# A change to a kernel

A Trainium2 kernel in raw Bass. Each change is traced through the code before it is run; then its result is given, and at the end why.

## The inputs

From the reference program:

~~~python
D_MODEL = 1024
BATCH = 1
SEQ = 256
DEPTH = 2
N_MIXERS = 2
N_CONV_LAYERS = (DEPTH + 1) // 2
N_ATTN_LAYERS = DEPTH // 2
D_FF = 2816
CONV_WIDTH = 31
N_HEADS = 16
HEAD_DIM = D_MODEL // N_HEADS
D_ATTN = N_HEADS * HEAD_DIM
BLOCK_Q = 128
RMS_EPS = 1e-6
LN_EPS = 1e-5
_first_inputs = first_inputs
_narrow_inputs = first_inputs
DEPTH_2 = 1
MLA_HEADS = 8
MLA_NOPE = 128
MLA_ROPE = 64
MLA_V = 128
Q_LORA = 384
KV_LORA = 256
MOBA_HEADS = 8
MOBA_HD = 128
MOBA_BLOCK = 256
MOBA_TOPK = 3
MOBA_QCHUNK = 32
Q_BLOCK = 128
CONV_W = 3
ROPE_THETA = 10000.0
EPS = 1e-6
NEG = -1e30
N_BRANCH = 2
OFF_QLAT = 0
OFF_KVLAT = OFF_QLAT + Q_LORA
OFF_KPE = OFF_KVLAT + KV_LORA
OFF_MOBA = OFF_KPE + MLA_ROPE
OFF_GATE = OFF_MOBA + 3 * MOBA_HEADS * MOBA_HD
IN_COLS = OFF_GATE + N_BRANCH * D_MODEL
F32 = jnp.float32
DEPTH_3 = 1
ATT_HEADS = 8
ATT_HEAD_DIM = 64
ATT_QK_WIDTH = ATT_HEADS * 2 * ATT_HEAD_DIM
ATT_V_WIDTH = ATT_HEADS * 2 * ATT_HEAD_DIM
SSD_EXPAND = 2
SSD_HEAD_DIM = 64
def setup_inputs(seed=0):
    out = dict(first_inputs(seed))
    for name, value in second_inputs(seed + 1).items():
        if name != "x":
            out[name + "_2"] = value
    for name, value in third_inputs(seed + 2).items():
        if name != "x":
            out[name + "_3"] = value
    return out
def setup_inputs(seed=0):
    import zlib
    import numpy as np
    out = dict(_drawn_inputs(seed))
    spreads = {}
    factors = {'attn_norm_2': 8.0,
     'b_gate_2': 8.0,
     'q_norm_2': 8.0,
     'w_uq_2': 8.0,
     'kv_norm_2': 8.0,
     'w_o_mla_2': 2.685,
     'w_o_moba_2': 2.929,
     'ffn_norm_2': 8.0,
     'conv_b_2': 8.0,
     'conv_b_3': 3.359,
     'ssd_norm_w_3': 3.728,
     'lambda_q1_3': 3.079,
     'lambda_k1_3': 3.336,
     'lambda_q2_3': 3.204,
     'lambda_k2_3': 5.418,
     'subln_w_3': 8.0,
     'norm_ffn_w_3': 2.777,
     'b_group_router_3': 5.216,
     'b_expert_router_3': 8.0,
     'final_norm_w_3': 2.75}
    for name, (base, spread) in spreads.items():
        noise = np.random.default_rng([zlib.crc32(name.encode()), seed]).standard_normal(out[name].shape)
        drawn = base * np.exp(spread * noise) if base else spread * noise
        out[name] = jnp.asarray(drawn.astype(out[name].dtype))
    for name, factor in factors.items():
        out[name] = (out[name] * factor).astype(out[name].dtype)
    return out
~~~

## The kernel

This version passes the check below. Parts that the changes do not touch are left out, as marked.

~~~python
from contextlib import ExitStack
import numpy as np
import concourse.bass as bass
from concourse import mybir
P = 128
T = 2
S = T * P
DM = 1024
KC = DM // P
FF = 2816
FC = FF // P
NSLOT = 4
# ... lines 13 to 89 left out
        self.eng, self.sem = eng, sem
# ... lines 91 to 95 left out
        sem = done if done is not None else self.sem
# ... lines 97 to 104 left out
    def mark(self, ins):
        ins.then_inc(self.sem, 1)
        self.count[self.sem.name] = self.count.get(self.sem.name, 0) + 1
    def settle(self):
        self.eng.wait_ge(self.sem, self.count[self.sem.name])
# ... lines 110 to 112 left out
        _, per, k = self.loop
# ... lines 114 to 122 left out
        self.hR = sb("hR", [P, KC, S])
        self.hT = sb("hT", [P, KC, S])
        self.rstd = sb("rstd", [P, S])
        self.both = sb("both", [P, 2 * S])
# ... lines 127 to 129 left out
        self.big = sb("big", [P, 24, S])
# ... lines 131 to 135 left out
        self.wk = sb("wk", [P, 9216])
        self.ss = sb("ss", [P, 16])
        self.bank = ps("bank", [P, 8, 512])
        self.w_loaded = [self.sem(f"w_loaded{i}") for i in range(NSLOT)]
        self.w_used = self.sem("w_used")
# ... lines 141 to 155 left out
    def sem(self, name):
        return self.ctx.enter_context(self.nc.semaphore(name))
# ... lines 158 to 160 left out
    def p(self, name, n, k=1):
        a = PARAM[name] + n
        return self.par[:, a:a + k]
# ... lines 164 to 170 left out
    def slot(self, slot, off, a, b):
        return self.ring[:, slot, off:off + a * b].rearrange("p (a b) -> p a b", a=a)
def rows_of(w, c0, n, k0=0, k=None):
# ... lines 174 to 176 left out
    TOTAL = {}
    UNITS = 0
    KIND = None
# ... lines 180 to 182 left out
    def banks_left(self, pe):
        pass
# ... lines 185 to 190 left out
    def name_sems(self, sem):
        pass
# ... lines 193 to 199 left out
    def at(self, sem, value):
        return value + self.base[sem.name]
    def slot_of(self, j):
        return (self.u0 + j) % NSLOT
    def loaded(self, j):
        return self.k.w_loaded[self.slot_of(j)]
    def loads(self, j, i=0):
        return (i + (self.u0 + j) // NSLOT + 1) * UNIT_INC
    def freed(self, j, i=0):
        return i * NSLOT + self.u0 + j + 1
    def used(self, j):
        return j + self.u0 + NSLOT + 1
    def sp(self, sp):
        pass
    def pe(self, pe):
        pass
# ... lines 216 to 223 left out
    def name_sems(self, sem):
        self.turned = sem("turned")
        self.ones_loaded = sem("ones_loaded")
# ... lines 227 to 261 left out
def pair(ap):
    return ap.rearrange("p (a n) -> p a n", a=2)
def over(row, n):
    return row.rearrange("p (a n) -> p a n", a=1).to_broadcast([P, n, S])
# ... lines 266 to 273 left out
    KIND = "Norm"
    TOTAL = {"h_ready": 4, "sq_ready": 4, "acc_ready": 1, "sum_ready": 1, "mean_ready": 1, "root_ready": 1, "rstd_ready": 1}
# ... lines 276 to 280 left out
        self.mean_ready = sem("mean_ready")
        self.root_ready = sem("root_ready")
        self.rstd_ready = sem("rstd_ready")
        self.t_ready = sem("t_ready")
        self.col_ready = sem("col_ready")
    def __init__(self, k, name, gain, scaled=False, column=False):
        self.TOTAL = {**self.TOTAL, "t_ready": 4 * scaled, "col_ready": int(column)}
        super().__init__(k, name)
        self.gain, self.scaled, self.fence = gain, scaled, False
# ... lines 290 to 313 left out
        acc = self.sq(0)
# ... lines 315 to 332 left out
    def h_waits(self, pe, c):
        if c % 2 == 0:
            pe.wait_ge(self.h_ready, self.at(self.h_ready, c // 2 + 1))
# ... lines 336 to 345 left out
    def sum(self, pe):
        k, nc = self.k, self.k.nc
        pe.wait_ge(self.acc_ready, self.at(self.acc_ready, 1))
        for c in range(2):
            last = nc.tensor.matmul(k.bank[:, 4, 0:S], k.c("ones"), self.sq(0)[:, c, :], start=c == 0, stop=c == 1)
        last.then_inc(self.sum_ready, 1)
class FinalThenNorm(Norm):
    TOTAL = {"h_ready": 4, "sq_ready": 8, "acc_ready": 1, "sum_ready": 1, "mean_ready": 1, "root_ready": 1, "rstd_ready": 1}
# ... lines 354 to 382 left out
        second, first = k.both[:, 0:S], k.both[:, S:2 * S]
# ... lines 384 to 391 left out
        second, first = k.both[:, 0:S], k.both[:, S:2 * S]
# ... lines 393 to 400 left out
    def sum(self, pe):
        k, nc = self.k, self.k.nc
        pe.wait_ge(self.acc_ready, self.at(self.acc_ready, 1))
        for bank, of in ((5, self.fsq(0)), (4, self.sq(0))):
            for c in range(2):
                last = nc.tensor.matmul(k.bank[:, bank, 0:S], k.c("ones"), of[:, c, :], start=c == 0, stop=c == 1)
        last.then_inc(self.sum_ready, 1)
class TokenNorm(Norm):
    TOTAL = {"h_ready": 4, "sq_ready": 4, "acc_ready": 1, "sum_ready": 1, "mean_ready": 1, "root_ready": 1, "rstd_ready": 1}
    def name_sems(self, sem):
        super().name_sems(sem)
        self.turned = sem("turned")
        self.xn_ready = sem("xn_ready")
# ... lines 414 to 465 left out
    KIND, TOTAL = "Rms", {"squared": 4, "var_ready": 2, "root_ready": 2}
    fence = False
    def name_sems(self, sem):
        self.squared = sem("squared")
        self.var_ready = sem("var_ready")
        self.root_ready = sem("root_ready")
        self.stored = sem("stored")
        self.scaled = sem("scaled")
# ... lines 474 to 476 left out
    def quarter(self, ap, n):
        return ap[:, n // 2, (n % 2) * 512:(n % 2 + 1) * 512]
    def act(self, act, chain):
        k, nc = self.k, self.k.nc
        rounds, per = self.experts.last, 4 * self.experts.PAIRS
# ... lines 482 to 521 left out
class GatedUp(Stage):
    UNITS = FC // 2
    TOTAL = {"up_ready": FC // 2, "scaled": FC, "gate_ready": FC, "hid_done": FC}
    fence = False
    def name_sems(self, sem):
        self.up_ready = sem("up_ready")
        self.scaled = sem("scaled")
        self.gate_ready = sem("gate_ready")
        self.hid_done = sem("hid_done")
    def __init__(self, k, name, norm, w):
        super().__init__(k, name)
        self.norm, self.w = norm, w
    def hid_chunk(self, n):
        return self.hid_done, self.at(self.hid_done, n + 1)
    def sp(self, sp):
        for j in range(self.UNITS):
            slot = self.slot_of(j)
            parts = [(self.k.slot(slot, 0, KC, 512)[:, :, h * 256:(h + 1) * 256], rows_of(self.w, j * 256 + h * FF, 256))
# ... lines 540 to 545 left out
        norm = self.norm
# ... lines 547 to 562 left out
    def multiplied(self, eng, n):
        if n % 2:
            eng.wait_ge(self.k.w_used, self.used(n // 2))
        else:
            eng.wait_ge(self.up_ready, self.at(self.up_ready, n // 2 + 1))
    def t(self, n):
        a = (n % 4) * 2 * S
        return pair(self.k.wk[:, a:a + 2 * S])
    def act(self, act, chain):
        k, nc = self.k, self.k.nc
        for n in range(FC):
            act.wait_ge(self.scaled, self.at(self.scaled, n + 1))
            gate = self.t(n)[:, 0, :]
            nc.scalar.activation(gate, gate, ACT.Silu).then_inc(self.gate_ready, 1)
    def dve(self, dve, chain):
        k, nc = self.k, self.k.nc
        norm = self.norm
        def unit(n):
            dve.wait_ge(self.gate_ready, self.at(self.gate_ready, n + 1))
            nc.vector.tensor_tensor(k.big[:, n, :], self.t(n)[:, 0, :], self.t(n)[:, 1, :], ALU.mult).then_inc(self.hid_done, 1)
# ... lines 583 to 590 left out
class SevenUp(GatedUp):
    KIND = "Seven"
    TOTAL = {**GatedUp.TOTAL, "combined": FC // 2, "turns": 1, "p1_taken": FC}
    SW, WORK = 3072, 6144
    late = 0
    P1, P2, P6, P5, P7, P3, P4 = 0, 1, 2, 4, 5, 6, 7
    def name_sems(self, sem):
        super().name_sems(sem)
        self.combined = sem("combined")
        self.turns = sem("turns")
        self.p1_taken = sem("p1_taken")
    def quarter(self, j, half, up):
        return self.k.slot(self.slot_of(j), 0, KC, 512)[:, 4 * half:4 * half + 4, up * 256:(up + 1) * 256]
    def s(self, j, n):
        a = (j % 2) * self.SW + (n if n < 3 else 2) * 1024
        return self.quarter(j, 0, 1) if n == 2 else self.k.wk[:, a:a + 1024].rearrange("p (c n) -> p c n", c=4)
    def b(self, half, t):
        return self.k.hR[:, 4 * half:4 * half + 4, t * P:(t + 1) * P]
    def turn(self, n):
        k = self.k
        rows = (k.drow, k.wrow, None, k.both)[n]
        return self.b(0, 1) if n == 2 else rows[:, :].rearrange("p (c n) -> p c n", c=4)
    def factors(self, j):
        a, b = self.quarter, self.b
        return {self.P1: (a(j, 0, 0), b(0, 0)), self.P2: (a(j, 1, 0), b(1, 0)), self.P3: (self.s(j, 3), b(1, 1)),
                self.P4: (a(j, 1, 1), self.turn(3)), self.P5: (self.s(j, 0), self.turn(0)),
                self.P6: (self.s(j, 1), self.turn(1)), self.P7: (self.s(j, 2), self.turn(2))}
    def blocks(self, n, a, k):
        o = self.WORK + (n % 3) * 7 * P
        return self.k.wk[:, o + a * P:o + (a + k) * P].rearrange("p (b n) -> p b n", b=k)
    def product(self, n, p, k=1):
        return self.k.bank[:, 2 * (n % 4) + p // 4, (p % 4) * P:(p % 4 + k) * P].rearrange("p (b n) -> p b n", b=k)
    def t(self, n):
        return pair(self.k.wk[:, self.WORK + (n % 3) * 7 * P:self.WORK + (n % 3) * 7 * P + 2 * S])
    def banks_left(self, pe):
        pe.wait_ge(self.scaled, self.at(self.scaled, FC - 2))
    def pe(self, pe):
        k, nc, norm = self.k, self.k.nc, self.norm
# ... lines 629 to 638 left out
        for j in range(self.UNITS):
# ... lines 640 to 661 left out
            for m in range(2):
# ... lines 663 to 665 left out
                if n == 2:
                    pe.wait_ge(norm.mean_ready, norm.at(norm.mean_ready, 1))
                products(n, raw + made).then_inc(k.w_used if m else self.up_ready, 1)
    def act(self, act, chain):
        nc = self.k.nc
        def take_p1(n):
            self.multiplied(act, n)
            nc.scalar.activation(self.blocks(n, 5, 1), self.product(n, self.P1), ACT.Copy).then_inc(self.p1_taken, 1)
        take_p1(0)
        for n in range(FC):
            if n + 1 < FC:
                take_p1(n + 1)
            act.wait_ge(self.scaled, self.at(self.scaled, n + 1))
            gate = self.t(n)[:, 0, :]
            nc.scalar.activation(gate, gate, ACT.Silu).then_inc(self.gate_ready, 1)
    def combine(self, dve, chain, j):
        v, a = self.k.nc.vector, self.quarter
        dve.wait_ge(self.loaded(j), self.loads(j))
        if j >= 2:
            dve.wait_ge(self.k.w_used, self.used(j - 2))
# ... lines 686 to 700 left out
    def dve(self, dve, chain):
        k, v = self.k, self.k.nc.vector
        def twice(ap):
            return ap.to_broadcast([P, 2, P])
        def unit(n):
            dve.wait_ge(self.gate_ready, self.at(self.gate_ready, n + 1))
            v.tensor_tensor(k.big[:, n, :], self.t(n)[:, 0, :], self.t(n)[:, 1, :], ALU.mult).then_inc(self.hid_done, 1)
        dve.wait_ge(self.norm.rstd_ready, self.norm.at(self.norm.rstd_ready, 1))
        for n in range(FC):
            dve.wait_ge(self.p1_taken, self.at(self.p1_taken, n + 1))
            chain(v.tensor_tensor(self.blocks(n, 0, 5)[:, 0:5:4, :], twice(self.blocks(n, 5, 1)), self.product(n, self.P2, 2), ALU.add))
            chain(v.tensor_tensor(self.blocks(n, 5, 2), twice(self.blocks(n, 4, 1)), self.product(n, self.P5, 2), ALU.add))
            chain.mark(v.tensor_tensor(self.blocks(n, 1, 2), self.blocks(n, 5, 2), self.product(n, self.P3, 2), ALU.add))
            chain(v.tensor_tensor(self.blocks(n, 3, 1), self.blocks(n, 6, 1), self.product(n, self.P5), ALU.add))
            v.tensor_tensor(self.t(n), self.t(n), over(k.rstd[:, :], 2), ALU.mult).then_inc(self.scaled, 1)
            if n:
                unit(n - 1)
            if n % 2:
                j = n // 2 + 2
                if j < self.UNITS:
                    self.combine(dve, chain, j)
# ... lines 722 to 782 stand in the diff
    def name_sems(self, sem):
        self.out_ready = sem("out_ready")
    def __init__(self, k, name, src, chunks, w, scale=1.0, bias=None, by=None, banks=(4, 5, 6, 7), begun=False):
        self.banks, self.begun = banks, begun
        self.UNITS = -(-chunks // 4)
        super().__init__(k, name)
        self.src, self.chunks, self.w, self.scale, self.bias, self.by = src, chunks, w, scale, bias, by
        self.x0 = 4 * k.x_turn
        k.x_turn += 1
    def sp(self, sp):
        for j in range(self.UNITS):
            n = min(4, self.chunks - 4 * j)
            sp.wait_ge(self.k.w_used, self.freed(j))
            sp.dma_start(self.k.slot(self.slot_of(j), 0, n, DM), rows_of(self.w, 0, DM, 4 * j, n)).then_inc(self.loaded(j), UNIT_INC)
    def one(self, j, c, o):
# ... lines 798 to 800 left out
        return k.nc.tensor.matmul(k.bank[:, self.banks[o // 2], (o % 2) * S:(o % 2 + 1) * S], w[:, c, o * P:(o + 1) * P],
                                  self.src[:, n, :], start=n == 0 and o % 2 == 0, stop=n == self.chunks - 1,
                                  skip_group_check=True)
    def begin(self, pe, b):
        pe.wait_ge(self.loaded(0), self.loads(0))
# ... lines 806 to 808 left out
    def pe(self, pe):
# ... lines 810 to 813 left out
        for j in range(end):
            pe.wait_ge(self.loaded(j), self.loads(j))
            for c in range(4):
                if self.by:
                    pe.wait_ge(*self.by.hid_chunk(4 * j + c))
# ... lines 819 to 821 left out
        pe.wait_ge(self.loaded(end), self.loads(end))
        left = self.chunks - 4 * end
        if self.by:
            pe.wait_ge(*self.by.hid_chunk(self.chunks - 1))
# ... lines 826 to 848 left out
class SevenDown(Project):
    UNITS = 6
    KIND = "Seven"
    TOTAL = {"up_ready": 6, "combined": 6, "p1_taken": 1}
    WORK = 6144
    P1, P6, P5, P7, P3, P2, P4 = ORDER = range(7)
    BANK = (4, 5, 6, 7, 1, 0, 3)
    def __init__(self, k, name, src, w, scale, by):
        super().__init__(k, name, src, FC, w, scale, by=by)
    def name_sems(self, sem):
        self.out_ready = sem("up_ready")
        self.made = sem("combined")
        self.p1_taken = sem("p1_taken")
# ... lines 862 to 870 left out
    def quarter(self, j, half, upper):
        return self.k.slot(self.slot_of(j), half * 2048, self.n(j), DM)[:, :, upper * 512:(upper + 1) * 512]
    def s(self, j, n):
        if n == 2:
            return self.quarter(j, 0, 1)
        size = self.n(j) * 512
        a = ((j + 1) % 2 * 3072 if j < self.UNITS - 1 else self.WORK) + min(n, 2) * size
        return self.k.wk[:, a:a + size].rearrange("p (i n) -> p i n", i=self.n(j))
    def b(self, j, half, t):
        a = half * (FC // 2) + 2 * j
        return self.src[:, a:a + self.n(j), t * P:(t + 1) * P]
    def turn(self, j, n):
        if n == 2:
            return self.b(j, 0, 1)
        if j == self.UNITS - 1:
            return (self.k.drow, self.k.wrow, None, self.k.both)[n][:, 0:P].rearrange("p (i n) -> p i n", i=1)
        return self.k.hT[:, 4 * (1 - j % 2) + min(n, 2), :].rearrange("p (i n) -> p i n", i=2)
    def factors(self, j, p):
        a, b = self.quarter, self.b
        return ((a(j, 0, 0), b(j, 0, 0)), (self.s(j, 1), self.turn(j, 1)), (self.s(j, 0), self.turn(j, 0)),
                (self.s(j, 2), self.turn(j, 2)), (self.s(j, 3), b(j, 1, 1)), (a(j, 1, 0), b(j, 1, 0)),
                (a(j, 1, 1), self.turn(j, 3)))[p]
    def product(self, j, p):
        k = self.k
        a, b = self.factors(j, p)
        for i in range(self.n(j)):
            for m in range(4):
                last = k.nc.tensor.matmul(k.bank[:, self.BANK[p], m * P:(m + 1) * P], a[:, i, m * P:(m + 1) * P], b[:, i, :],
                                          start=j + i + m == 0, stop=j == self.UNITS - 1, skip_group_check=True)
        return last
# ... lines 901 to 923 left out
    def prepare(self, dve, chain, j):
# ... lines 925 to 937 left out
    def sum(self, n):
        a = self.WORK + 1536 + n * 512
        return self.k.wk[:, a:a + 512].rearrange("p (c n) -> p c n", c=4)
# ... lines 941 to 944 left out
        self.k.nc.scalar.activation(self.sum(0), self.out(self.P1), ACT.Copy, scale=self.scale).then_inc(self.p1_taken, 1)
# ... lines 946 to 979 left out
class ConvModule(Stage):
# ... lines 981 to 990 left out
        self.norm = norm
    def name_sems(self, sem):
        self.first_scaled = sem("first_scaled")
        self.up_ready = sem("up_ready")
        self.gate_ready = sem("gate_ready")
# ... lines 996 to 1001 left out
        self.mean_ready = sem("mean_ready")
# ... lines 1003 to 1007 left out
        self.scaled = sem("scaled")
        self.hid_done = sem("hid_done")
# ... lines 1010 to 1033 left out
        norm = self.norm
# ... lines 1035 to 1054 left out
        for c, taps, bank in ((6, range(self.TAPS), 4), (7, range(self.TAPS), 5),
                              (5, range(self.TAPS - self.SHARED, self.TAPS), 6)):
# ... lines 1057 to 1118 left out
    def dve(self, dve, chain):
# ... lines 1120 to 1125 left out
        def unit(c):
            dve.wait_ge(self.gate_ready, c + 1)
            chain(nc.vector.scalar_tensor_tensor(self.u(c)[:, 30:], self.glu(c)[:, 0:S], k.p("conv_b_pw1", c),
                                                 k.big[:, 16 + c, :], ALU.add, ALU.mult), self.u_ready)
        tapped = {"all": 0}
        def tap(c, j):
# ... lines 1132 to 1134 left out
            else:
                dve.wait_ge(self.tap_done, tapped[c])
                ins = nc.vector.scalar_tensor_tensor(acc, self.shifted(c, j), w, acc, ALU.mult, ALU.add)
# ... lines 1138 to 1171 left out
class Heads(Stage):
    G = 8
# ... lines 1174 to 1179 left out
        self.norm, self.h = norm, h
# ... lines 1181 to 1193 left out
    def project_qk(self, pe, g, bank=0):
# ... lines 1195 to 1197 left out
        sem, count = self.qk_free(g)
# ... lines 1199 to 1216 left out
    def h_waits(self, pe, c):
        norm = self.norm
        if self.h is self.k.hR:
            norm.h_waits(pe, c)
        elif c == 0:
            pe.wait_ge(norm.t_ready, norm.at(norm.t_ready, 4))
# ... lines 1223 to 1385 left out
    KIND = "Softmax"
# ... lines 1387 to 1390 left out
    TOTAL = dict.fromkeys(("qk_ready", "qk_taken", "v_taken", "rope_done", "s_ready", "max_ready", "exp_ready",
                           "w_ready", "wt_ready", "pt_ready", "o_ready", "o_taken"), Heads.G)
# ... lines 1393 to 1479 left out
    TOTAL = {**Softmax.TOTAL, "qk_taken": 0}
# ... lines 1481 to 1483 left out
        self.COMP, self.SCALE, self.half, self.cos, self.sin, self.OUT = comp, scale, half, cos, sin, out
# ... lines 1485 to 1520 left out
    def __init__(self, k, name, parts, fills, late, lat=None):
# ... lines 1522 to 1576 left out
class Latent(Stage):
# ... lines 1578 to 1581 left out
    KIND, TOTAL = "Rms", {"taken": 4, "squared": 1, "sum_ready": 1, "var_ready": 1, "root_ready": 1}
    def __init__(self, k, name, norm):
        super().__init__(k, name)
        self.norm = norm
# ... lines 1586 to 1593 left out
    def sp(self, sp):
        w = self.k.arg["w_in_2"][0]
        parts = [(self.k.slot(self.slot_of(0), 0, KC, 512), rows_of(w, 0, 512))]
        sp.wait_ge(self.k.w_used, self.freed(0))
        for dst, src in parts:
            sp.dma_start(dst, src).then_inc(self.loaded(0), UNIT_INC // len(parts))
        parts = [(self.k.slot(self.slot_of(1), 0, KC, 192), rows_of(w, 512, 192))]
        sp.wait_ge(self.k.w_used, self.freed(1))
        for dst, src in parts:
# ... lines 1603 to 1666 left out
    def scale(self, dve, chain):
# ... lines 1668 to 1679 left out
class Mla(Softmax):
# ... lines 1681 to 1684 left out
    TOTAL = {**Softmax.TOTAL, "rope_done": Heads.G // 2}
    fence = False
    def name_sems(self, sem):
        super().name_sems(sem)
        self.v_ready = sem("v_ready")
# ... lines 1690 to 1692 left out
    def sp(self, sp):
        for j in range(self.UNITS):
            s = self.slot_of(j)
            uq, w = self.k.slot(s, 0, 3, 384), self.k.arg["w_uq_2"][0]
            parts = [(uq[:, :, h * P:(h + 1) * P], rows_of(w, (2 * j + h) * 192, P)) for h in range(2)]
# ... lines 1698 to 1727 left out
        bank = self.qk_bank(g)
# ... lines 1729 to 1744 left out
    def scores(self, pe, g):
# ... lines 1746 to 1751 left out
        for cols, qs, n in ((slice(0, P), slice(0, P), P), (slice(P, TRI), slice(P, S), S)):
            first = nc.tensor.matmul(k.bank[:, 3, cols], q[:, qs], kn[:, 0:n], start=True, stop=False)
            if g % 2 and n == P:
                first.then_inc(k.w_used, 1)
            last = nc.tensor.matmul(k.bank[:, 3, cols], qr[:, qs], kr[:, 0:n], start=False, stop=True)
        last.then_inc(self.s_ready, 1)
    def take_qk(self, act, g):
# ... lines 1759 to 1761 left out
        nc.scalar.activation(self.qk(g), k.bank[:, self.qk_bank(g), :], ACT.Copy).then_inc(self.qk_taken, 1)
    def take_back(self, act, g, chain):
        self.take_v(act, g)
    def rope(self, dve, g, chain):
# ... lines 1766 to 1768 left out
        dve.wait_ge(self.qk_ready, self.at(self.qk_ready, g + 1))
        self.prior(dve, self.s_ready, g - 2)
        t1, raw, out = k.wk[:, self.T1:self.T1 + S], k.bank[:, 7, 0:S], self.qr(g // 2)
        chain.mark(nc.vector.tensor_tensor(t1, raw, k.c("cos64"), ALU.mult))
# ... lines 1773 to 1794 stand in the diff
        self.UNITS = len(self.order)
        super().__init__(k, name)
        self.ya, self.wa, self.yb, self.wb, self.w_in, self.ga, self.gb, self.bias = ya, wa, yb, wb, w_in, ga, gb, bias
    def parts(self, c):
        a, ga, gb = (0, self.ya, self.wa, c * P), (2, self.k.hT, self.w_in, self.ga + c * P), (3, self.k.hT, self.w_in, self.gb + c * P)
        b = (1, self.yb, self.wb, c * P)
        return [[ga, gb, a, b]] if self.per == 1 else [[ga, gb, a], [b]]
    def hid_chunk(self, n):
        return self.merged, self.at(self.merged, n + 1)
    def view(self, j, n, chunks):
        return self.k.slot(self.slot_of(j), n * KC * P, chunks, P)
    def sp(self, sp):
        for j, (c, u) in enumerate(self.order):
            parts = [(self.view(j, n, src.shape[1]), rows_of(w, col, P)) for n, (_, src, w, col) in enumerate(self.parts(c)[u])]
            sp.wait_ge(self.k.w_used, self.freed(j))
            for dst, src in parts:
                sp.dma_start(dst, src).then_inc(self.loaded(j), UNIT_INC // len(parts))
    def part(self, c, u, n):
        k, nc = self.k, self.k.nc
        half, src, w, col = self.parts(c)[u][n]
        v, chunks = self.view(self.order.index((c, u)), n, src.shape[1]), src.shape[1]
        out = k.bank[:, 2 * (c % 2) + 1 - half // 2, (half % 2) * S:(half % 2 + 1) * S]
# ... lines 1817 to 1819 left out
    def gate(self, pe, n):
        pe.wait_ge(self.loaded(0), self.loads(0))
        self.part(0, 0, n)
# ... lines 1823 to 1866 stand in the diff
            pe.wait_ge(self.heads.o_taken, self.heads.at(self.heads.o_taken, self.heads.G))
            self.unit(pe, 0, 2)
        for j in range(1 if self.heads else 2, self.UNITS):
            c, u = self.order[j]
            if c >= 2 and u == 0:
                pe.wait_ge(self.merged, self.at(self.merged, c - 1))
            self.unit(pe, j)
# ... lines 1874 to 1928 stand in the diff
    TWO_PI = (6.28125, 0.0019350051879882812, 3.0199157663e-07)
    def name_sems(self, sem):
        self.reduced = sem("reduced")
        self.sin_ready = sem("sin_ready")
        self.dots = sem("dots")
        self.lam_exp = sem("lam_exp")
    def sp(self, sp):
        k = self.k
        sp.dma_start(k.con[:, FIRST:], k.arg["constants"][:, FIRST:]).then_inc(k.con_loaded, 16)
        sp.dma_start(k.row[:, :], k.arg["rows"].to_broadcast([P, N_ROW])).then_inc(k.row_loaded, 16)
        sp.dma_start(k.pos[:, :], k.arg["positions_3"].to_broadcast([P, S])).then_inc(k.pos_loaded, 16)
    def pe(self, pe):
        pe.wait_ge(self.k.con_loaded, 16)
# ... lines 1942 to 1967 left out
        src = ang
# ... lines 1969 to 1981 left out
        self.norm = norm
# ... lines 1983 to 1985 left out
class SubNorm(Stage):
    KIND, TOTAL = "Rms", dict.fromkeys(("squared", "sum_ready", "var_ready", "root_ready"), 1)
# ... lines 1988 to 2048 left out
class StepSizes(Stage):
# ... lines 2050 to 2062 left out
        self.norm = norm
    def scratch(self, a, n):
        return self.k.wk[:, self.SCRATCH + a:self.SCRATCH + a + n]
    def sp(self, sp):
        parts = [(self.k.slot(self.slot_of(0), 0, KC, 32), rows_of(self.k.arg["w_in_3"][0], 9216, 32))]
        sp.wait_ge(self.k.w_used, self.freed(0))
        for dst, src in parts:
# ... lines 2070 to 2085 left out
    def turn(self, pe):
        k, nc = self.k, self.k.nc
        pe.wait_ge(self.tail_ready, 1)
        for t in range(T):
            last = nc.tensor.transpose(k.bank[0:32, 7, S + t * P:S + (t + 1) * P], k.sd[:, 4 + t, :], k.c("ident"))
        last.then_inc(self.rows_turned, 1)
# ... lines 2092 to 2102 left out
        chain(nc.scalar.activation(self.scratch(128, 64), self.scratch(64, 64), ACT.Exp, scale=-1.0))
        chain(nc.scalar.activation(self.scratch(128, 64), self.scratch(128, 64), ACT.Ln, bias=1.0), self.log_ready)
# ... lines 2105 to 2109 left out
    def steps(self, dve, chain):
        k, nc, two = self.k, self.k.nc, self.two
        v, a, log = two(self.scratch(0, 64)), two(self.scratch(64, 64)), two(self.scratch(128, 64))
        bias = k.r("dt_bias_3").rearrange("p (a n) -> p a n", a=1).to_broadcast([P, T, 32])
# ... lines 2114 to 2126 left out
class Ssd(Stage):
    G, R, D = 8, 4, 64
# ... lines 2129 to 2133 left out
        self.sub, self.dt, self.merge = sub, dt, None
    PAD, CV, SV, SEG, XT, XDT, XW, CB, ZS, TMP, Y = 0, 1036, 2060, 3084, 4108, 4620, 5132, 5388, 5772, 6284, 7308
    def name_sems(self, sem):
        self.copied = sem("copied")
        self.conv_done = sem("conv_done")
# ... lines 2139 to 2154 left out
        self.pads_zero = sem("pads_zero")
# ... lines 2156 to 2401 left out
        self.norm, self.experts = norm, None
# ... lines 2403 to 2414 left out
        parts = [(self.k.slot(s, 0, KC, 72)[:, :, 0:8], rows_of(self.k.arg["w_group_router_3"][0], 0, 8)),
                          (self.k.slot(s, 0, KC, 72)[:, :, 8:72], rows_of(self.k.arg["w_expert_router_3"][0], 0, 64))]
        sp.wait_ge(self.k.w_used, self.freed(0))
        for dst, src in parts:
# ... lines 2419 to 2435 left out
        last = nc.tensor.matmul(k.bank[:, 6, 64:128], k.c("ones"), k.oh[:, 2, 0, :], start=False, stop=True, skip_group_check=True)
# ... lines 2437 to 2440 left out
        for b, src in ((5, k.dest), (6, k.wgt)):
# ... lines 2442 to 2456 left out
        sm, wk = k.small, k.wk
# ... lines 2458 to 2475 left out
        bias = k.row[:, a:a + 72]
# ... lines 2477 to 2498 left out
        nb, end, big = wk[:, 600:664], wk[:, 664:728], wk[:, 728:792]
# ... lines 2500 to 2525 left out
class Experts(Stage):
    UNITS = NBLK * 3
    ROUND = 12
    PAIRS = 2
# ... lines 2530 to 2545 left out
    G, XG, SI, HI, HT, Y, GW, TM = 0, 512, 1536, 2048, 2560, 3072, 4096, 4608
# ... lines 2547 to 2561 left out
    def loaded(self, j):
        return self.e_loaded[j % self.NRING]
    def loads(self, j, i=0):
        return (2 * i + j // self.NRING + 1) * UNIT_INC
# ... lines 2566 to 2668 left out
    def dve(self, dve, chain):
# ... lines 2670 to 2707 left out
        with dve.Fori(0, n) as i:
            chain.enter(i, m * 8, [(self.sel_ready, m), (self.gw_ready, m), (self.hid_ready, m), (self.put_taken, m * 4),
                                   (self.xg_taken, m)])
            for s in range(m):
# ... lines 2712 to 2718 left out
                up, gate = (ap.rearrange("q (p a) -> q p a", a=4) for ap in (k.bank[:, 3, :], self.w(self.SI, 512)))
# ... lines 2720 to 2730 left out
    a, big, plan = k.arg, k.big, []
    def ffn(i, n, g):
        norm = Norm(k, f"n{i}{n}", ("norm_g", g * KC))
        up = norm.up = SevenUp(k, f"up{i}{n}", norm, a["ffn_w_in"][i, n])
        beside = [Angles(k, "ang")] if g == 0 else []
        up.down = SevenDown(k, f"dn{i}{n}", big, a["ffn_w_out"][i, n], 0.5, up)
# ... lines 2737 to 2739 left out
        norm = Norm(k, f"n{i}b", ("norm_g", (3 * i + 1) * KC), scaled=i == 0, column=i == 1)
# ... lines 2741 to 2750 left out
def merged(k):
    return k.wk[:, 0:KC * S].rearrange("p (c n) -> p c n", c=KC)
def second_block(k):
    a, big, mt = k.arg, k.big, merged(k)
    w_in = a["w_in_2"][0]
    norm = FinalThenNorm(k, "n2a", "final_g", 0)
    lat = Latent(k, "lat", norm)
    moba = Roped(k, "moba", norm, k.hT, w_in, 704, 1728, 2752, 1, 128.0 ** -0.5, 64, k.c("cos128"), k.c("sin128"), 8)
    mla = Mla(k, "mla", lat)
# ... lines 2760 to 2766 stand in the diff
    return plan + [norm, up, up.down]
def third_block(k):
    a, big, mt = k.arg, k.big, merged(k)
    w_in = a["w_in_3"][0]
    cos, sin = k.ang[:, 0:S], k.ang[:, S:2 * S]
    norm = FinalThenNorm(k, "n3a", "final_norm_2", KC, column=True)
    diff = Roped(k, "diff", norm, k.hR, w_in, 0, DM, 2 * DM, 2, 0.125, 32, cos, sin, 16)
    sub, dt = SubNorm(k, "sub", diff), StepSizes(k, "dt", norm)
    ssd = Ssd(k, "ssd", sub, dt)
# ... lines 2776 to 2782 stand in the diff
    experts.final = FinalNorm(k, "f3", "final_norm_w_3", experts)
    return plan + [route, experts, experts.final]
def stages(k):
    return [Setup(k, "setup")] + first_block(k) + second_block(k) + third_block(k)
def build(nc, arg, only=None):
# ... lines 2788 to 2794 left out
        k.drow, k.wrow = k.sb("drow", [P, 2 * S]), k.sb("wrow", [P, 2 * S])
# ... lines 2796 to 2836 left out
def kernel(**inputs):
# ... lines 2838 to 2841 left out
    arg = {n: nc.dram_tensor("in_" + n, a.shape, mybir.dt.from_np(a.dtype), kind="ExternalInput").ap()
           for n, a in arrays.items()}
    arg["out"] = nc.dram_tensor("out", (1, S, DM), F32, kind="ExternalOutput").ap()
    arg["decay_rows"] = nc.dram_tensor("decay_rows", (32, S), F32, kind="Internal").ap()
# ... lines 2846 to 2848 left out
~~~

## The check

Each version is built for the chip and then run in the instruction-level simulator with its race detector on. The run must end, and the outputs must be finite and agree with the reference within bounds. A version can fail by a data race, a semaphore race, a deadlock, NaN or inf, wrong values, a read of memory that it has not written, or a refusal by the build. The simulator fills memory that was never written with NaN and refuses most reads of bytes that still belong to an earlier tile.

## Change 1, to the kernel above

~~~diff
--- before.py
+++ after.py
@@ -722,61 +722,143 @@
                 else:
                     self.down.prepare(dve, chain, j - self.UNITS)
         unit(FC - 1)
-class ConvUp(GatedUp):
+class ConvUp(SevenUp):
     PAD = S + 2
-    TOTAL = {}
-    WORK = 6144
+    SEVEN = [j for j in range(FC // 2) if j % 3]
+    TOTAL = {**GatedUp.TOTAL, "combined": len(SEVEN), "turns": 1, "p1_taken": 2 * len(SEVEN)}
     def name_sems(self, sem):
-        self.up_ready = sem("up_ready")
-        self.scaled = sem("scaled")
+        super().name_sems(sem)
+        self.tap_taken = sem("tap_taken")
         self.conv_done = sem("conv_done")
-        self.gate_ready = sem("gate_ready")
-        self.hid_done = sem("hid_done")
         self.pads_zero = sem("pads_zero")
     def padded(self, n):
-        a = self.WORK + (n % 2) * 2 * self.PAD
+        a = self.WORK + 2 * 7 * P + (n % 2) * 2 * self.PAD
         return self.k.wk[:, a:a + 2 * self.PAD].rearrange("p (a n) -> p a n", a=2)
+    def blocks(self, n, a, k):
+        o = self.WORK + (n % 2) * 7 * P
+        return self.k.wk[:, o + a * P:o + (a + k) * P].rearrange("p (b n) -> p b n", b=k)
+    def turn(self, n):
+        return self.k.hT[:, 0:2, :].rearrange("p c (h n) -> p (c h) n", h=2) if n == 2 else super().turn(n)
     def acc(self, n, h):
-        a = self.WORK + 4 * self.PAD + (2 * (n % 2) + h) * S
-        return self.k.wk[:, a:a + S]
-    def gate(self, n):
-        a = self.WORK + 4 * self.PAD + (4 + n % 2) * S
-        return self.k.wk[:, a:a + S]
+        return self.k.big[:, n if h else FC + n % 2, :]
     def taps(self, n, h, j):
         return self.k.p("conv_w_2", j * 2 * FC + h * FC + n)
+    def is_seven(self, n):
+        return n // 2 in self.SEVEN
+    def rank(self, n):
+        return 2 * self.SEVEN.index(n // 2) + n % 2 + 1
+    def pe(self, pe):
+        k, nc, norm = self.k, self.k.nc, self.norm
+        for n in range(FC):
+            j, m = n // 2, n % 2
+            if m == 0:
+                pe.wait_ge(self.loaded(j), self.loads(j))
+                if self.is_seven(n):
+                    pe.wait_ge(self.combined, self.at(self.combined, self.SEVEN.index(j) + 1))
+                    pe.wait_ge(self.turns, self.at(self.turns, 1))
+            if self.at(self.scaled, n - 3) > 0:
+                pe.wait_ge(self.scaled, self.at(self.scaled, n - 3))
+            if n == 2:
+                pe.wait_ge(norm.mean_ready, norm.at(norm.mean_ready, 1))
+            if self.is_seven(n):
+                f = self.factors(j)
+                for p in (self.P1, self.P2, self.P3, self.P6, self.P5, self.P7, self.P4):
+                    w, h = f[p]
+                    for c in range(4):
+                        last = nc.tensor.matmul(k.bank[:, 2 * (n % 4) + p // 4, (p % 4) * P:(p % 4 + 1) * P],
+                                                w[:, c, m * P:(m + 1) * P], h[:, c, :], start=c == 0, stop=c == 3)
+            else:
+                w = k.slot(self.slot_of(j), 0, KC, 512)
+                for c in range(KC):
+                    if n == 0:
+                        norm.h_waits(pe, c)
+                    for h in range(2):
+                        last = nc.tensor.matmul(k.bank[:, 2 * (n % 4), h * S:(h + 1) * S], w[:, c, h * 256 + m * P:h * 256 + (m + 1) * P],
+                                                k.hR[:, c, :], start=c == 0 and h == 0, stop=c == KC - 1, skip_group_check=True)
+            last.then_inc(k.w_used if m else self.up_ready, 1)
+            if n == 0:
+                norm.sum(pe)
     def act(self, act, chain):
         k, nc = self.k, self.k.nc
+        def silu(n):
+            act.wait_ge(self.conv_done, n + 1)
+            nc.scalar.activation(self.acc(n, 0), self.acc(n, 0), ACT.Silu).then_inc(self.gate_ready, 1)
         for n in range(FC):
-            act.wait_ge(self.conv_done, n + 1)
+            if self.is_seven(n):
+                self.multiplied(act, n)
+                nc.scalar.activation(self.blocks(n, 5, 1), self.product(n, self.P1), ACT.Copy).then_inc(self.p1_taken, 1)
+            act.wait_ge(self.scaled, self.at(self.scaled, n + 1))
             if n >= 2:
-                act.wait_ge(self.hid_done, n - 1)
-            nc.scalar.activation(self.gate(n), self.acc(n, 0), ACT.Silu).then_inc(self.gate_ready, 1)
+                act.wait_ge(self.hid_done, self.at(self.hid_done, n - 1))
+            for h in range(2):
+                last = nc.scalar.activation(self.acc(n, h), self.padded(n)[:, h, 2:2 + S], ACT.Identity, scale=self.taps(n, h, 2),
+                                            bias=k.p("conv_b_2", h * FC + n))
+            last.then_inc(self.tap_taken, 1)
+            if n:
+                silu(n - 1)
+        silu(FC - 1)
+    def combine(self, dve, chain, j):
+        v, a = self.k.nc.vector, self.quarter
+        dve.wait_ge(self.loaded(j), self.loads(j))
+        dve.wait_ge(self.k.w_used, self.used(j - 2))
+        chain(v.tensor_tensor(self.s(j, 0), a(j, 0, 1), a(j, 1, 1), ALU.add))
+        chain.mark(v.tensor_tensor(self.s(j, 2), a(j, 0, 0), a(j, 0, 1), ALU.subtract))
+        chain(v.tensor_tensor(self.s(j, 1), self.s(j, 0), a(j, 0, 0), ALU.subtract))
+        chain(v.tensor_tensor(self.s(j, 3), a(j, 1, 0), self.s(j, 1), ALU.subtract), self.combined)
     def dve(self, dve, chain):
-        k, nc = self.k, self.k.nc
-        norm = self.norm
-        def unit(n):
-            dve.wait_ge(self.gate_ready, n + 1)
-            nc.vector.tensor_tensor(k.big[:, n, :], self.acc(n, 1), self.gate(n), ALU.mult).then_inc(self.hid_done, 1)
-        for m in range(2):
-            chain(nc.vector.memset(self.padded(m)[:, :, 0:2], 0.0), self.pads_zero)
-        dve.wait_ge(norm.rstd_ready, norm.at(norm.rstd_ready, 1))
-        for n in range(FC):
-            self.multiplied(dve, n)
-            chain(nc.vector.tensor_tensor(self.padded(n)[:, :, 2:], pair(k.bank[:, n % 4, :]), over(k.rstd[:, :], 2), ALU.mult),
-                  self.scaled)
-            for tap in (2, 1, 0):
+        k, v, norm, b, t = self.k, self.k.nc.vector, self.norm, self.b, self.turn
+        def twice(ap):
+            return ap.to_broadcast([P, 2, P])
+        def convolve(n):
+            dve.wait_ge(self.tap_taken, n + 1)
+            for tap in (1, 0):
                 for h in range(2):
                     acc, src = self.acc(n, h), self.padded(n)[:, h, tap:tap + S]
-                    if tap == 2:
-                        last = nc.vector.tensor_scalar(acc, src, self.taps(n, h, 2), k.p("conv_b_2", h * FC + n), ALU.mult, ALU.add)
-                    else:
-                        last = nc.vector.scalar_tensor_tensor(acc, src, self.taps(n, h, tap), acc, ALU.mult, ALU.add)
-                chain(last, self.conv_done if tap == 0 else None)
+                    last = v.scalar_tensor_tensor(acc, src, self.taps(n, h, tap), acc, ALU.mult, ALU.add)
+                    if tap == 0 and h:
+                        last.then_inc(self.conv_done, 1)
+                    elif tap:
+                        chain.mark(last)
+                if tap:
+                    chain.settle()
+        def unit(n):
+            dve.wait_ge(self.gate_ready, self.at(self.gate_ready, n + 1))
+            v.tensor_tensor(k.big[:, n, :], self.acc(n, 1), self.acc(n, 0), ALU.mult).then_inc(self.hid_done, 1)
+        for m in range(2):
+            chain(v.memset(self.padded(m)[:, :, 0:2], 0.0), self.pads_zero)
+        self.combine(dve, chain, 1)
+        dve.wait_ge(norm.rstd_ready, norm.at(norm.rstd_ready, 1))
+        chain.mark(v.tensor_tensor(t(0), b(0, 1), b(0, 0), ALU.subtract))
+        chain(v.tensor_tensor(t(2), b(1, 1), b(0, 1), ALU.subtract))
+        chain(v.tensor_tensor(t(1), b(1, 1), t(0), ALU.subtract))
+        chain(v.tensor_tensor(t(3), b(1, 0), t(1), ALU.subtract), self.turns)
+        for n in range(FC):
+            if self.is_seven(n):
+                dve.wait_ge(self.p1_taken, self.at(self.p1_taken, self.rank(n)))
+                chain(v.tensor_tensor(self.blocks(n, 0, 5)[:, 0:5:4, :], twice(self.blocks(n, 5, 1)), self.product(n, self.P2, 2), ALU.add))
+                chain(v.tensor_tensor(self.blocks(n, 5, 2), twice(self.blocks(n, 4, 1)), self.product(n, self.P5, 2), ALU.add))
+                chain.mark(v.tensor_tensor(self.blocks(n, 1, 2), self.blocks(n, 5, 2), self.product(n, self.P3, 2), ALU.add))
+                chain(v.tensor_tensor(self.blocks(n, 3, 1), self.blocks(n, 6, 1), self.product(n, self.P5), ALU.add))
+                src = self.blocks(n, 0, 4).rearrange("p (a h) n -> p a (h n)", a=2)
+            else:
+                self.multiplied(dve, n)
+                src = pair(k.bank[:, 2 * (n % 4), :])
+            if n > 1:
+                dve.wait_ge(self.conv_done, n - 1)
+            chain(v.tensor_tensor(self.padded(n)[:, :, 2:], src, over(k.rstd[:, :], 2), ALU.mult), self.scaled)
             if n:
-                unit(n - 1)
-            if n >= FC - 3 and n % 2:
-                self.down.prepare(dve, chain, (n - FC + 3) // 2)
+                convolve(n - 1)
+            if n > 1:
+                unit(n - 2)
+            j = n // 2 + 2
+            if n % 2 and j in self.SEVEN:
+                self.combine(dve, chain, j)
+            if n == FC - 3:
+                self.down.prepare(dve, chain, 0)
+        convolve(FC - 1)
+        unit(FC - 2)
         unit(FC - 1)
+        self.down.prepare(dve, chain, 1)
 class Project(Stage):
     TOTAL = {"out_ready": 3}
     fence = False
@@ -1773,22 +1855,14 @@
         rotated(nc.vector, chain, out, raw, k.c("sin64"), 32)
         chain(nc.vector.tensor_tensor(out, out, t1, ALU.add), self.rope_done)
 class Merge(Stage):
-    KIND = "Seven"
-    S_AT, WORK = 3584, 6656
-    P1, P2, P6, P5, P7, P3, P4 = 0, 1, 2, 4, 5, 6, 7
+    TOTAL = {"gate_ready": 2 * KC, "merged": KC}
     fence = False
     def name_sems(self, sem):
         self.gate_ready = sem("gate_ready")
-        self.merged = sem("hid_done")
-        self.combined = sem("combined")
-        self.turns = sem("turns")
-        self.p1_taken = sem("p1_taken")
-        self.summed = sem("scaled")
+        self.merged = sem("merged")
     def __init__(self, k, name, ya, wa, yb, wb, w_in, ga, gb, bias, heads=None):
         self.heads = heads
         self.per = 1 if yb.shape[1] == KC else 2
-        self.c0 = self.per
-        self.TOTAL = {"gate_ready": 2 * KC, "hid_done": KC, "turns": 1, **dict.fromkeys(("combined", "p1_taken", "scaled"), KC - self.c0)}
         self.order = [(c, u) for c in range(KC) for u in range(self.per)]
         if self.per == 2:
             self.order[0:4] = [(0, 0), (1, 0), (0, 1), (1, 1)]
@@ -1823,44 +1897,12 @@
     def gates(self, pe):
         for n in range(2):
             self.gate(pe, n)
-    def banks_left(self, pe):
-        pe.wait_ge(self.merged, self.at(self.merged, KC - 1))
-    def first(self, c):
-        return self.order.index((c, 0))
-    def quarter(self, c, half, second):
-        return self.view(self.first(c), second, KC)[:, 4 * half:4 * half + 4, :]
-    def s(self, c, n):
-        a = self.S_AT + (c % 2) * 1536 + min(n, 2) * 512
-        return self.quarter(c, 0, 1) if n == 2 else self.k.wk[:, a:a + 512].rearrange("p (c n) -> p c n", c=4)
-    def b(self, half, t):
-        return self.k.hT[:, 4 * half:4 * half + 4, t * P:(t + 1) * P]
-    def turn(self, n):
-        k = self.k
-        return self.b(0, 1) if n == 2 else (k.drow, k.wrow, None, k.both)[n][:, :].rearrange("p (c n) -> p c n", c=4)
-    def blocks(self, c, a, k):
-        o = self.WORK + (c % 2) * 7 * P
-        return self.k.wk[:, o + a * P:o + (a + k) * P].rearrange("p (b n) -> p b n", b=k)
-    def product(self, c, p, k=1):
-        return self.k.bank[:, 4 + 2 * (c % 2) + p // 4, (p % 4) * P:(p % 4 + k) * P].rearrange("p (b n) -> p b n", b=k)
-    def seven(self, pe, c):
-        k, a, b, s, t = self.k, self.quarter, self.b, self.s, self.turn
-        for p, w, h in ((self.P1, a(c, 0, 0), b(0, 0)), (self.P2, a(c, 1, 0), b(1, 0)), (self.P3, s(c, 3), b(1, 1)),
-                        (self.P6, s(c, 1), t(1)), (self.P5, s(c, 0), t(0)), (self.P7, s(c, 2), t(2)), (self.P4, a(c, 1, 1), t(3))):
-            if p == self.P3:
-                pe.wait_ge(self.combined, self.at(self.combined, c - self.c0 + 1))
-                pe.wait_ge(self.turns, self.at(self.turns, 1))
-            for q in range(4):
-                last = k.nc.tensor.matmul(self.product(c, p)[:, 0, :], w[:, q, :], h[:, q, :], start=q == 0, stop=q == 3)
-        return last
     def unit(self, pe, j, n0=0):
         c, u = self.order[j]
         if n0 == 0:
             pe.wait_ge(self.loaded(j), self.loads(j))
-        seven = c >= self.c0 and u == 0
-        for n in range(2 if seven else n0, len(self.parts(c)[u])):
+        for n in range(n0, len(self.parts(c)[u])):
             last = self.part(c, u, n)
-        if seven:
-            last = self.seven(pe, c)
         last.then_inc(self.k.w_used, 1)
     def pe(self, pe):
         if self.heads:
@@ -1874,55 +1916,21 @@
     def act(self, act, chain):
         k, nc = self.k, self.k.nc
         for c in range(KC):
-            act.wait_ge(self.k.w_used, self.used(self.first(c)))
-            if c >= self.c0:
-                nc.scalar.activation(self.blocks(c, 5, 1), self.product(c, self.P1), ACT.Copy).then_inc(self.p1_taken, 1)
-                act.wait_ge(self.summed, self.at(self.summed, c - self.c0 + 1))
-            elif self.per == 2:
-                act.wait_ge(self.k.w_used, self.used(self.order.index((c, 1))))
+            act.wait_ge(self.k.w_used, self.used(self.order.index((c, self.per - 1))))
             if c >= 2:
                 act.wait_ge(self.merged, self.at(self.merged, c - 1))
             for h in range(2):
                 kw = {"bias": k.p(self.bias, h * KC + c)} if self.bias else {}
-                gate = k.wk[:, 2048 + (2 * (c % 2) + h) * S:2048 + (2 * (c % 2) + h + 1) * S]
-                if c >= self.c0:
-                    src = self.blocks(c, 2 * h, 2).rearrange("p b n -> p (b n)")
-                else:
-                    src = k.bank[:, 2 * (c % 2), h * S:(h + 1) * S]
-                nc.scalar.activation(gate, src, ACT.Sigmoid, **kw).then_inc(self.gate_ready, 1)
-    def combine(self, dve, chain, c):
-        v, a = self.k.nc.vector, self.quarter
-        j = self.first(c)
-        dve.wait_ge(self.loaded(j), self.loads(j))
-        chain(v.tensor_tensor(self.s(c, 0), a(c, 0, 1), a(c, 1, 1), ALU.add))
-        chain.mark(v.tensor_tensor(self.s(c, 2), a(c, 0, 0), a(c, 0, 1), ALU.subtract))
-        chain(v.tensor_tensor(self.s(c, 1), self.s(c, 0), a(c, 0, 0), ALU.subtract))
-        chain(v.tensor_tensor(self.s(c, 3), a(c, 1, 0), self.s(c, 1), ALU.subtract), self.combined)
+                nc.scalar.activation(k.wk[:, 2048 + (2 * (c % 2) + h) * S:2048 + (2 * (c % 2) + h + 1) * S],
+                                     k.bank[:, 2 * (c % 2), h * S:(h + 1) * S], ACT.Sigmoid, **kw).then_inc(self.gate_ready, 1)
     def dve(self, dve, chain):
-        k, v, b, t = self.k, self.k.nc.vector, self.b, self.turn
-        def twice(ap):
-            return ap.to_broadcast([P, 2, P])
-        self.combine(dve, chain, self.c0)
-        dve.wait_ge(k.w_used, self.used(self.c0 - 1))
-        chain.mark(v.tensor_tensor(t(0), b(0, 1), b(0, 0), ALU.subtract))
-        chain(v.tensor_tensor(t(2), b(1, 1), b(0, 1), ALU.subtract))
-        chain(v.tensor_tensor(t(1), b(1, 1), t(0), ALU.subtract))
-        chain(v.tensor_tensor(t(3), b(1, 0), t(1), ALU.subtract), self.turns)
+        k, nc = self.k, self.k.nc
         for c in range(KC):
-            if c >= self.c0:
-                dve.wait_ge(self.p1_taken, self.at(self.p1_taken, c - self.c0 + 1))
-                chain(v.tensor_tensor(self.blocks(c, 0, 5)[:, 0:5:4, :], twice(self.blocks(c, 5, 1)), self.product(c, self.P2, 2), ALU.add))
-                chain(v.tensor_tensor(self.blocks(c, 5, 2), twice(self.blocks(c, 4, 1)), self.product(c, self.P5, 2), ALU.add))
-                chain.mark(v.tensor_tensor(self.blocks(c, 1, 2), self.blocks(c, 5, 2), self.product(c, self.P3, 2), ALU.add))
-                chain(v.tensor_tensor(self.blocks(c, 3, 1), self.blocks(c, 6, 1), self.product(c, self.P5), ALU.add), self.summed)
-            if c + 2 > self.c0 and c + 2 < KC:
-                self.combine(dve, chain, c + 2)
-            if self.per == 2:
-                dve.wait_ge(k.w_used, self.used(self.order.index((c, 1))))
             dve.wait_ge(self.gate_ready, self.at(self.gate_ready, 2 * c + 2))
             both = k.wk[:, 2048 + 2 * (c % 2) * S:2048 + 2 * (c % 2 + 1) * S]
-            chain(v.tensor_tensor(k.wk[:, 3072:3072 + 2 * S], k.bank[:, 2 * (c % 2) + 1, :], both, ALU.mult))
-            chain(v.tensor_tensor(k.wk[:, c * S:(c + 1) * S], k.wk[:, 3072:3072 + S], k.wk[:, 3072 + S:3072 + 2 * S], ALU.add), self.merged)
+            chain(nc.vector.tensor_tensor(k.wk[:, 3072:3072 + 2 * S], k.bank[:, 2 * (c % 2) + 1, :], both, ALU.mult))
+            chain(nc.vector.tensor_tensor(k.wk[:, c * S:(c + 1) * S], k.wk[:, 3072:3072 + S], k.wk[:, 3072 + S:3072 + 2 * S],
+                                          ALU.add), self.merged)
 class Angles(Stage):
     fence = False
     MAGIC = 12582912.0
@@ -2760,7 +2768,7 @@
     merge = Merge(k, "mrg2", big[:, 0:8, :], a["w_o_mla_2"][0], big[:, 8:16, :], a["w_o_moba_2"][0], w_in, 3776, 4800, "b_gate_2",
                   mla)
     plan = [norm, lat, moba, mla, Attentions(k, "att2", [moba, mla], (lambda pe: merge.gate(pe, 0), lambda pe: merge.gate(pe, 1)), lat.scale, lat), merge,
-            Project(k, "out2", mt, KC, a["w_out_2"][0], by=merge, banks=(0, 4, 1, 5))]
+            Project(k, "out2", mt, KC, a["w_out_2"][0], by=merge)]
     norm = Norm(k, "n2b", ("ffn_norm_2", 0))
     up = ConvUp(k, "cup", norm, a["w_up_2"][0])
     up.down = SevenDown(k, "dn2", big, a["w_down_2"][0], 1.0, up)
@@ -2776,7 +2784,7 @@
     merge = Merge(k, "mrg3", big[:, 16:24, :], a["w_branch_attn_3"][0], big[:, 0:16, :], a["w_branch_ssd_3"][0], w_in, 9248, 10272, None)
     ssd.merge = merge
     plan = [norm, ScaledAngles(k, "ang", norm), diff, dt, Attentions(k, "att3", [diff], (lambda pe: None, dt.project), norm.finish), sub, ssd, merge,
-            Project(k, "out3", mt, KC, a["w_out_3"][0], by=merge, banks=(0, 4, 1, 5)),
+            Project(k, "out3", mt, KC, a["w_out_3"][0], by=merge),
             TokenNorm(k, "n3b", ("norm_ffn_w_3", 0))]
     route = plan[-1].route = Route(k, "route", plan[-1])
     experts = route.experts = Experts(k, "moe", route)
~~~

### Trace

1. The hunks in order.
 - `ConvUp`: parent becomes `SevenUp`. `SEVEN`, `tap_taken`, `blocks`, `turn` and `rank` are new; `TOTAL`, `padded` and `acc` are changed. `pe`, `act`, `combine` and `dve` are rewritten. It touches `wk`, `hT`, `big`, drow/wrow/both, the ring and banks 0-7.
 - `Merge` fields: no `KIND`; semaphores are only `gate_ready` and `merged`.
 - `Merge` methods: `banks_left`, `seven`, `combine`, turns and blocks are removed; `act` and `dve` read banks 0-3 only.
 - `out2` and `out3`: `banks` falls back to (4,5,6,7).

2. Counts. `SEVEN` = 1,2,4,5,7,8,10, seven units. `combine` is called for 1 before the loop, then at n=1,5,7,11,13,17 for j=2,4,5,7,8,10. That is seven `combined` increments, in the order that `index(j)+1` assumes. `p1_taken` gets 14 and `rank` runs 1..14 (n=2 gives 1, n=21 gives 14). `up_ready` gets 11; `scaled`, `gate_ready` and `hid_done` get 22; `turns` gets 1. All match `TOTAL`, so the base of a following Seven stage stays right. `tap_taken`, `conv_done` and `pads_zero` use absolute values; only this stage names them in the printed Seven classes.

3. `wk` layout. `s` spans 0..6144. `blocks` spans 6144..7936 with n%2, `padded` spans 7936..8968, below 9216. No region meets another. `acc(n,0)` is `big[22 or 23]`, inside 24 chunks, and `acc(n,1)` is `big[n]`.

4. PE and banks. Trip n=0 writes bank 0, n=1 bank 2, n=2 banks 4-5, n=3 banks 6-7, n=4 banks 0-1 after `scaled` 1. `norm.sum` uses bank 4 and n=2 waits `mean_ready`, which follows the read of bank 4. At n=0 `at(self.scaled, -3)` is at most a value already reached. Last trip n=21 waits `scaled` 18, so n=17 has left banks 2-3.
 Does bank 0 still have a merge reader? `out2` waits `merged` 8 through `by`, so no. Banks 4-7 of `out2` are read before the `h_ready` values that n=0 waits for at every even c.

5. Start flags. In a direct unit the start falls on c=0,h=0 and clears the bank's bits; h=1 then overwrites where the bits are clear, as the Trainium skill's PSUM page states. In a seven unit each product's four matmuls finish before the next start in that bank, so cleared bits hurt no open group. The algebra of `factors`, `combine` (s0=a01+a11, s1=s0-a00, s2=a00-a01, s3=a10-s1) and the four DVE sums agrees with what the seven form uses.

6. Direct units need `hR` intact. `SevenUp.turn(2)` would overwrite `b(0,1)`, but the override sends it to `hT[:, 0:2, :]`, [P,4,128] after the rearrange. The source `b(0,1)` stays unmodified. `SevenDown.turn(1, n)` lands on `hT[0..2]`: can it overwrite turn(2) while PE reads? `prepare(1)` comes after DVE waited `p1_taken` for n=21, which ACT gives only after `w_used` of unit 10. PE is done by then. `prepare(0)` uses `hT[4..6]` and `wk` 3072..6144, last read by unit 7, done before n=19.

7. `s` reuse: s(2) at n=1 takes 0..3072, s(4) at n=5 waits `used(2)`, s(7) at n=11 waits `used(5)`, s(10) at n=17 waits `used(8)`. For j=1, `used(-1)` is the last use of the previous stage, which also ends its reads of merged `wk[0:2048]`. The in-place s(j,2) touches only a slot that PE reads after `combined`.

8. `padded` and `blocks` reuse. DVE writes `padded(n)` after `conv_done` n-1, which closes its own reads of n-2; the ACT read of n-2 was closed by `tap_taken` n-1 inside `convolve(n-2)`. ACT writes `blocks(n,5,1)` after having waited `scaled` n in trip n-1, so n-2 has been read. `acc(n,0)`: ACT waits `hid_done` n-1, so `unit(n-2)` has finished with that slot.
 Tap 0 increments only on h=1: is h=0 complete? The PSUM page calls the ScalarE and VectorE queues strict FIFO, but it does not state a completion guarantee for the unmarked h=0 write. The old loop also put its one signal on the last of two such writes; this supports but does not prove the detector's acceptance. Between taps 1 and 0 both writes are marked and settled.

9. `chain(..., self.scaled)` keeps a count, while `SevenUp` increments `scaled` without `chain`. If that count lags the base, its wait is weak. Would a read of `padded` then be unordered? `convolve(n-1)` waits `tap_taken` n, and ACT gave that after `at(self.scaled, n)`; the order holds anyway. The lines of `chain` that settle the value are left out. Old `Merge` also chained onto the same Seven semaphores.

10. Deadlock, trip n. ACT needs PE n, then DVE `scaled` n, then `hid_done` n-1. DVE after `scaled` runs `convolve(n-1)`, needing `tap_taken` n from ACT trip n-1, and `unit(n-2)`, needing silu(n-2), also from trip n-1, which needs `convolve(n-2)` from DVE trip n-1. All point backwards. PE n=2 needs `turns`, which needs `rstd_ready`, which needs the `norm.sum` issued after n=0. At the end DVE does `convolve(21)`, ACT silu(21), DVE `unit(21)`: closed.

11. Handover to `SevenDown`. `banks_left` waits `scaled` 20, so banks 4-7 of n=18,19 are free; n=20 and 21 sit in banks 0-3, as in `SevenUp`. The rest of its PE waits are left out. `prepare(0)` at n=19 reads chunks 0,1,11,12, all final by `unit(17)`.

12. `Merge` reduced. ACT waits `used` of the last part of c, for per=2 c=0 that is order index 2; DVE waits `gate_ready` 2c+2, which carries the PE order. PE of c>=2 waits `merged` c-1, freeing banks 2*(c%2) and the next. The temp 3072..3584 is reused only after a chained add. `out2` and `out3` write banks 4-7, which the merge no longer uses; for `mrg2`, `o_taken` closes the attention. The last SSD readers of these banks are in lines left out.

13. Operands. Each DVE `tensor_tensor` has at most one PSUM input and writes fp32 SBUF; ACT `Identity` takes [P,1] scale and bias. All are legal.

14. Early writes: `combine(chain, 1)` writes `wk` 3072..6144 and the memset writes 7936.. ahead of the `rstd_ready` wait in `dve`, and `norm.sum` on PE reads `sq(0)`. The place of `sq` is left out; nothing printed puts it in those columns.

15. No printed line yields a fault. The riskiest new access is turn(2) in `hT[0:2]` against `prepare(1)`, closed by `p1_taken` 14 behind `w_used` of unit 10. What remains is the hidden placement of `sq`. The forecast is a pass.

Verdict before the run: it passes the check (chance of passing: 77 in 100).

### Result

The version passed the check. It also gave the right result on a Trainium2 chip.

## Why change 1 passed

A near version failed with a data race:

~~~text
RaceCondition: Single-core race (core 0)
WRITE(wk) without proper synchronization with prior op READ(wk) which is DVE instruction #1655, but this WRITE is only synchronized with DVE instructions through #1654.
Prior Instruction I-14370 : DVE TensorScalarPtr wait:S[dve_chain]>=931 out=[dt.float32@big_set+5888:[[6144, 128], [1, 256]]] in=[dt.float32@wk_set+8452:[[9216, 128], [1, 256]], dt.float32@par_set+378:[[774, 128], [1, 1]], dt.float32@big_set+5888:[[6144, 128], [1, 256]]] op0=AluOpType.mult reverse0=False op1=AluOpType.add reverse1=False apply_transpose=False is_tensor_scalar_addr=False is_scalar_tensor_tensor=True is_tensor_tensor_scan=False negate_second_output=False 
[cut]
~~~

From that version to this one:

~~~diff
--- before.py
+++ after.py
@@ -844,4 +844,6 @@
                 self.multiplied(dve, n)
                 src = pair(k.bank[:, 2 * (n % 4), :])
+            if n > 1:
+                dve.wait_ge(self.conv_done, n - 1)
             chain(v.tensor_tensor(self.padded(n)[:, :, 2:], src, over(k.rstd[:, :], 2), ALU.mult), self.scaled)
             if n:
~~~

`padded(n)` alternates two buffers in `wk`, so its write by the `tensor_tensor` chained to `self.scaled` reuses what `convolve(n-2)` read. In `convolve`, tap 1 is marked and settled, but the two tap-0 instructions are not; only h=1 signals, through `conv_done`.

The near version lacked `dve.wait_ge(self.conv_done, n - 1)`. Its message fits: input `wk` offset 8452 is 7936 + 516, the odd buffer, half 0, tap 0; output 5888 is 23 × 256, `acc(n, 0)` for odd n. The reader is #1655, and the write was synchronised only through #1654. The writer is not printed; likely it is that `padded(n)` write in a direct unit at n = 7, 13 or 19. A seven unit first chains later DVE work, and n = 6, 12, 18 follow a `combine` that does so.

In this version `conv_done` at n-1 means the h=1 instruction of `convolve(n-2)` has completed. The checker accepts that as covering the h=0 read just before it on the same queue. n = 0 and 1 reuse nothing, so `n > 1` is enough.

The rule comes from the message: issue order on DVE does not order a later write after an earlier read. The Trainium skill likewise says the VectorE drain does not make a same-engine read-after-write safe; it gives no such measurement for this write-after-read.

The trace in hindsight. The forecast was right. Step 8 decided it: it names the `padded` reuse, closes it with `conv_done` n-1 and asks whether the unsignalled h=0 instruction is covered. The run answers that for the checker: the h=1 increment covers it. The near version shows the reuse was a real risk there; step 15 instead ranked turn(2) against `prepare(1)` as riskiest.



Step 9 rested on the hidden body of `chain`, step 11 on the hidden PE waits of `SevenDown`, step 12 on hidden SSD readers, and step 14 on the hidden place of `sq`. The simulator pass settles these for the checker; the separate chip run gave right results but does not prove each order.

To carry over. When a double-buffered DVE operand is rewritten after instructions that no longer settle individually, find for each rewrite the wait that covers the last read two trips earlier, on the path with the fewest chained instructions as well.
